# A change to a kernel

A Trainium2 kernel in raw Bass for eight cores. Each change is traced through the code before it is run; then its result is given, and at the end why.

## The inputs

From the reference program:

~~~python
D_MODEL = 1024
BATCH = 32
SEQ = 2048
DEPTH = 1
MIX_WIDTH = D_MODEL
POOL_WIDTH = MIX_WIDTH // 2
POOL_WINDOWS = (2, 4, 8, 16)
POOL_GROUPS = len(POOL_WINDOWS)
POOL_CH = POOL_WIDTH // POOL_GROUPS
SGU_WIDTH = MIX_WIDTH - POOL_WIDTH
SGU_HEADS = 4
SGU_HD = SGU_WIDTH // SGU_HEADS
CHUNK = 128
IN_COLS = POOL_WIDTH + 2 * SGU_WIDTH
D_FF = int(math.ceil((8 * D_MODEL / 3) / 256) * 256)
LN_EPS = 1e-5
DEEPNORM_ALPHA = float((2.0 * DEPTH) ** 0.25)
DEEPNORM_BETA = float((8.0 * DEPTH) ** -0.25)
kernel_name = "hybrid_pool_sgu_deepnorm_layer"
def setup_inputs(seed: int = 0) -> dict:
    key = jax.random.key(seed)
    ks = jax.random.split(key, 16)
    f32 = jnp.float32
    def nrm(k, shape, scale):
        return jax.random.normal(k, shape, f32) * scale
    return {
        "x": jax.random.normal(ks[0], (BATCH, SEQ, D_MODEL), f32),
        "w_in": nrm(ks[1], (DEPTH, D_MODEL, IN_COLS), D_MODEL ** -0.5),
        "pool_w": nrm(ks[2], (DEPTH, POOL_GROUPS, POOL_CH, POOL_CH), POOL_CH ** -0.5),
        "pool_scale": 1.0 + nrm(ks[3], (DEPTH, POOL_WIDTH), 0.1),
        "sgu_ln_g": 1.0 + nrm(ks[4], (DEPTH, SGU_WIDTH), 0.01),
        "sgu_ln_b": nrm(ks[5], (DEPTH, SGU_WIDTH), 0.01),
        "sgu_w": nrm(ks[6], (DEPTH, SGU_HEADS, CHUNK, CHUNK), CHUNK ** -0.5),
        "sgu_b": 1.0 + nrm(ks[7], (DEPTH, SGU_HEADS, CHUNK), 0.01),
        "w_out": nrm(ks[8], (DEPTH, MIX_WIDTH, D_MODEL), MIX_WIDTH ** -0.5 * DEEPNORM_BETA),
        "ln1_g": 1.0 + nrm(ks[9], (DEPTH, D_MODEL), 0.01),
        "ln1_b": nrm(ks[10], (DEPTH, D_MODEL), 0.01),
        "w_gate_up": nrm(ks[11], (DEPTH, D_MODEL, 2 * D_FF), D_MODEL ** -0.5),
        "w_down": nrm(ks[12], (DEPTH, D_FF, D_MODEL), D_FF ** -0.5 * DEEPNORM_BETA),
        "ln2_g": 1.0 + nrm(ks[13], (DEPTH, D_MODEL), 0.01),
        "ln2_b": nrm(ks[14], (DEPTH, D_MODEL), 0.01),
    }
~~~

## The kernel

This version passes the check below. Parts that the changes do not touch are left out, as marked.

~~~python
import numpy as np
from contextlib import ExitStack
import concourse.bass as bass
import concourse.mybir as mybir
from concourse.bass_utils import run_bass_kernel_spmd
F32 = mybir.dt.float32
F16 = mybir.dt.float16
AF = mybir.ActivationFunctionType
ALU = mybir.AluOpType
N_CORES = 8
D = 1024
SEQ = 2048
TOK = 4 * SEQ
T = 1024
NT = TOK // T
# ... lines 16 to 25 left out
    def up(self, event):
        self.value += self.step
        self.when[event] = self.value
        return self.sem, self.step
    def at(self, event):
        return self.sem, self.when.get(event, 1)
class Banks:
    def __init__(self, full, free):
        self.full, self.free, self.bank = full, free, {}
    def room(self, b):
        return self.free[b].sem, self.full[b].value
    def fill(self, b, event):
        self.bank[event] = b
        return self.full[b].up(event)
# ... lines 40 to 43 left out
    def emptied(self, event):
        b = self.bank.get(event, 0)
        return self.free[b].sem, self.full[b].at(event)[1]
# ... lines 47 to 49 left out
    def wait_ge(self, sem, value):
        if value > self.passed.get(id(sem), 0):
            self.passed[id(sem)] = value
            self.engine.wait_ge(sem, value)
class Rehearsal:
    def then_inc(self, sem, step):
        return self
    def wait_ge(self, sem, value):
        return self
# ... lines 59 to 62 left out
IN_SLOT = {0: 1, 1: 2, 4: 3, 5: 4, 2: 5, 3: 6}
OUT_SLOT = (4, 5, 6, 0)
PHASES = (0, 1, 4, 5, 3, 6, 2)
DN_BLOCK = {0: 0, 1: 1, 2: 2, 5: 3, 3: 4, 4: 5, 6: 6}
XB, YB = (5, 6, 7, 4), (0, 1, 2, 3)
PLAIN_BANKS = (5, 6, 7, 4, 0, 1, 2, 3)
PLAIN = tuple((dh, k0, min(k0 + 2, NH)) for dh in range(2) for k0 in range(0, NH, 2))
KPARTS = ((0, 4), (4, 8), (8, 11))
# ... lines 71 to 74 left out
A_HALF = NJ * 1024
# ... lines 76 to 90 left out
def build_nc():
# ... lines 92 to 95 left out
    xT_d = din("xT", [NT, 2, 128, 4096])
    w_in_d = din("w_in", [6, 128, 2048])
# ... lines 98 to 101 left out
    sbB_d = din("sgu_bB", [128, 512])
# ... lines 103 to 121 left out
    with ExitStack() as es:
        def sb(name, shape, dt):
            return es.enter_context(nc.sbuf_tensor("sb_" + name, list(shape), dt))
        aR = sb("a", [128, 2 * NJ * 512], F16)
        hT = sb("hT", [128, 7 * 2048], F16)
        H = sb("h", [128, 12, D], F32)
        M = sb("mix", [128, 8, T], F16)
        XS = sb("xs", [128, 8192], F16)
        ring = sb("ring", [128, 7 * 2048], F16)
        g1B = sb("g1B", [128, D], F32)
        b1B = sb("b1B", [128, D], F32)
        g2B = sb("g2B", [128, D], F32)
        b2B = sb("b2B", [128, D], F32)
        Bsg = sb("Bsg", [128, 4, 128], F32)
        wsT = sb("wsT", [128, 4, 128], F16)
        ident = sb("ident", [128, 128], F16)
        g1T = sb("g1T", [128, 8], F32)
        b1T = sb("b1T", [128, 8], F32)
        sgT = sb("sgT", [128, 4], F32)
        scaleT = sb("scaleT", [128, 4], F32)
        cw = sb("cw", [128, 4, 16], F32)
        halo = sb("halo", [128, 4, 16], F16)
        ylast = sb("ylast", [128, 4], F32)
        nhalf = sb("nhalf", [128, 8], F32)
        st = sb("st", [128, 24, 8], F32)
        stv = sb("stv", [128, 8, 12], F32)
        junk = sb("junk", [128, D], F16)
        ps = es.enter_context(nc.psum_tensor("ps", [128, 8, 512], F32))
# ... lines 150 to 153 left out
        def landed(name):
            return signal(name, 16)
        banks = Banks([signal(f"bank{b}_full") for b in range(8)], [signal(f"bank{b}_free") for b in range(8)])
        plain_used = signal("plain_weights_used")
        ring_in = [landed(f"ring{s}_loaded") for s in range(7)]
        ring_cast = [landed(f"ring{s}_cast") for s in range(7)]
# ... lines 160 to 165 stand in the diff
        const_in = {n: landed("const_" + n) for n in (
            "ident", "sgT", "scaleT", "cw", "g1T", "b1T", "sguw", "mask", "sb", "bs", "poolw", "outp", "outs",
            "g1B", "b1B", "g2B", "b2B")}
        in_out = [landed(f"win{c}_stored") for c in range(6)]
        wout_out = [landed(f"wout{q}_stored") for q in range(4)]
        prep_in = [landed(f"prep{i}_loaded") for i in range(2)]
        prep_out = [landed(f"prep{i}_stored") for i in range(2)]
# ... lines 173 to 178 left out
        v_pool = signal("dve_pooled")
# ... lines 180 to 182 left out
        v_sgu = signal("dve_gated")
# ... lines 184 to 193 left out
        def hv(region, byte_lo, n):
            return region[:, byte_lo // 2: byte_lo // 2 + n]
        xp = hv(aR, XP_O, 4 * XP_W).rearrange("p (g t) -> p g t", g=4)
        yv = fv(aR, Y_O, T)
        uv = hv(aR, U_O, 4 * T).rearrange("p (h t) -> p h t", h=4)
        zv = hv(aR, Z_O, 8 * 512).rearrange("p (b c) -> p b c", b=8)
        z16 = [hv(aR, i * 2048, D) for i in range(4)] + [hv(hT, 24576, D), hv(hT, 26624, D), hv(aR, A_HALF, D),
                                                        hv(aR, A_HALF + 2048, D)]
        Xh = [XS[:, h * 4096:(h + 1) * 4096].rearrange("p (k t) -> p k t", k=8) for h in range(2)]
        foldW = hv(hT, 20480, 4096).rearrange("p (d g c) -> p d g c", d=2, g=4)
        wsg = H[:, 8:10, :].rearrange("p a c -> p (a c)").bitcast(F16).rearrange("p (d h c) -> p d h c", d=2, h=4)
        woutp = H[:, 10:12, :].rearrange("p a c -> p (a c)").bitcast(F16)
        poolw16 = hv(hT, 9216, 512)
        def rw(s, lo=0, hi=2048):
            return ring[:, s * 2048 + lo: s * 2048 + hi]
        def blk(s, i, n=1):
            return ring[:, s * 3584 + i * 512: s * 3584 + (i + n) * 512]
        def hTv(n, k0=0, k1=4):
            return hT[:, HB[n] * 2048 + k0 * 512: HB[n] * 2048 + k1 * 512]
        def av(half, j):
            return hv(aR, half * A_HALF + j * 1024, 512)
        def gv(b):
            return fv(hT, 12288 + (b % 4) * 2048, 512)
# ... lines 217 to 219 left out
        def tensor(e):
            w = Waits(e)
            turn = [0]
            def next_bank():
                turn[0] += 1
# ... lines 225 to 248 stand in the diff
                                   start=k == 0, stop=k == 7, skip_group_check=True)
                ins.then_inc(*banks.fill(bank, (kind, mt, c, half)))
            def transposes(mt, half, n):
                k = TR_ORDER[n]
                bank = next_bank()
                w.wait_ge(*banks.room(bank))
                w.wait_ge(*const_in["ident"].at(0))
                w.wait_ge(*a_z.at((mt, half * 4 + 3)))
                pv = ps[:, bank, :].bitcast(F16)
# ... lines 258 to 264 stand in the diff
                w.wait_ge(*banks.room(bank))
                for h in range(4):
# ... lines 267 to 272 stand in the diff
                    for g in range(4):
                        bank = next_bank()
                        w.wait_ge(*banks.room(bank))
                        o = g * 1024 + dh * 512
                        e.matmul(ps[:, bank, :], lhsT=poolw16[:, g * 128:(g + 1) * 128], rhs=woutp[:, o:o + 512], start=True,
# ... lines 278 to 297 stand in the diff
                                transposes(prev, done // 8, done % 8)
                                done += 1
            def gate(mt, half, h, bank):
                w.wait_ge(*v_z.at((mt, half * 4 + 3)))
                w.wait_ge(*v_set.at("wsT"))
                w.wait_ge(*banks.room(bank))
                for q in range(4):
# ... lines 305 to 333 stand in the diff
                                      5: (3, "T1", j % 3, False), 7: (4, "T3", 3, True), 3: (6, "B22", j % 3, False),
                                      4: (5, "T4", 3, False)}[name]
                w.wait_ge(*banks.room(bank))
                if i in (0, 1, 5) or mt > 1:
# ... lines 338 to 340 left out
                if j == 0:
                    if of[0] == "B":
                        for k in range(4):
                            w.wait_ge(*banks.emptied(("tr", mt, int(of == "B22"), k + (0 if of == "B11" else 4))))
# ... lines 345 to 348 left out
                for k in range(4):
                    ins = e.matmul(ps[:, bank, :], lhsT=wv[:, k, :], rhs=h[:, k, :], start=first and k == 0, stop=k == 3,
                                   skip_group_check=True)
                ins.then_inc(*banks.fill(bank, ("gu", mt, j, name)))
            def gate_up_stage(mt, down):
                gated = 0
                for name, j in gu_order():
                    product(mt, name, j)
                    if name in (2, 3) and mt < LAST and gated < 8 and j + (name == 3) >= 3:
                        gate(mt + 1, gated // 4, gated % 4, 5 + gated % 3)
                        gated += 1
                    if j + (name not in (1, 2, 6)) == NJ:
                        next(down)
            def down_phase(mt, at):
                prod = PHASES[at]
                of = {0: (aR, A11), 1: (aR, A12), 4: (aR, A11), 5: (aR, A21), 3: (hT, E1), 6: (aR, A22), 2: (aR, A12)}[prod]
                fill = XB if at % 2 == 0 else YB
                first = at in (0, 1, 3)
                for k0, k1 in KPARTS if at == 0 else ((0, NH),):
                    for i in range(4):
                        bank = fill[i]
                        if k0 == 0:
                            w.wait_ge(*banks.room(bank))
                        if at == 0:
                            w.wait_ge(*v_gu.at(("a1", mt, k1 - 1)))
                        elif at == 1:
                            w.wait_ge(*v_gu.at(("a1", mt, NJ - 1)))
                        elif at == 5:
# ... lines 377 to 379 left out
                        for k in range(k0, k1):
                            if k % 4 == 0:
                                w.wait_ge(*ring_in[dn_slot(at * 3 + k // 4)].at(("dn", mt, at * 3 + k // 4)))
                            ins = e.matmul(ps[:, bank, :], lhsT=hv(of[0], of[1] + k * 1024 + i * 256, 128),
                                           rhs=rw(dn_slot(at * 3 + k // 4), (k % 4) * 512, (k % 4 + 1) * 512),
                                           start=first and k == 0, stop=k == NH - 1, skip_group_check=True)
                        if k1 == NH:
                            ins.then_inc(*banks.fill(bank, ("dn", mt, prod, i)))
# ... lines 388 to 391 left out
            def plain_down_stage():
                for g, (dh, k0, k1) in enumerate(PLAIN):
                    s = dn_slot(g)
                    n = k1 - k0
                    rv = rw(s, 0, n * 1024).rearrange("p (k b c) -> p k b c", k=n, b=2)
                    for b in range(8):
                        bank = PLAIN_BANKS[b]
                        if k0 == 0:
                            w.wait_ge(*banks.room(bank))
                        w.wait_ge(*ring_cast[s].at(("plain", g, n - 1)))
                        for k in range(k0, k1):
                            for x in range(2):
                                f = k + NH * (x if dh == 0 else 1 - x)
                                w.wait_ge(*v_gu.at((("a1", "a2")[b // 4], 0, f)))
                                ins = e.matmul(ps[:, bank, :], lhsT=hv(aR, (b // 4) * A_HALF + f * 1024 + (b % 4) * 256, 128),
                                               rhs=rv[:, k - k0, x, :], start=k == 0 and x == 0, stop=k == NH - 1 and x == 1,
                                               skip_group_check=True)
                        if k1 == NH:
                            ins.then_inc(*banks.fill(bank, ("dn", 0, dh, b)))
                        elif b == 7:
# ... lines 412 to 419 stand in the diff
                down = plain_down_stage() if mt == 0 else down_stage(mt)
                gate_up_stage(mt, down)
                for _ in down:
# ... lines 423 to 430 left out
        def scalar(e):
            w = Waits(e)
            def v_gelu(mt, b):
# ... lines 434 to 436 left out
                elif mt == 1:
                    w.wait_ge(*v_z.at((0, b + 4)))
                e.activation(out=gv(b), in_=ps[:, b, :], func=AF.Gelu).then_inc(*banks.empty(("v", mt, b)))
            def xp_copy(mt, g, half):
                key = ("xp", mt, g, half)
                w.wait_ge(*banks.filled(key))
                e.activation(out=xp[:, g, 16 + half * 512:528 + half * 512], in_=ps[:, banks.bank.get(key, 0), :],
                             func=AF.Copy).then_inc(*banks.empty(key))
            def u_gelu(mt, c, half):
                key = ("u", mt, c, half)
                w.wait_ge(*banks.filled(key))
                e.activation(out=uv[:, c, half * 512:half * 512 + 512], in_=ps[:, banks.bank.get(key, 0), :],
                             func=AF.Gelu).then_inc(*banks.empty(key))
            def transposed(mt, half, n):
                k = TR_ORDER[n]
                key = ("tr", mt, half, k)
                w.wait_ge(*banks.filled(key))
                w.wait_ge(*const_in["g1T"].at(0))
                w.wait_ge(*const_in["b1T"].at(0))
                to = ("B11", "T3")[half] if k < 4 else ("B21", "B22")[half]
                pv = ps[:, banks.bank.get(key, 0), :].bitcast(F16)
# ... lines 458 to 472 left out
            def folded():
                for dh in range(2):
                    for g in range(4):
                        key = ("fold", dh, g)
                        w.wait_ge(*banks.filled(key))
                        e.activation(out=foldW[:, dh, g, :], in_=ps[:, banks.bank.get(key, 0), :],
# ... lines 479 to 501 left out
            def gate_up_stage(mt):
                for name, j in gu_order():
# ... lines 504 to 508 left out
                    if name == 1:
                        w.wait_ge(*banks.filled(key))
                        e.activation(out=s1, in_=ps[:, bank, :], func=AF.Copy).then_inc(*banks.empty(key))
                    elif name == 2:
                        w.wait_ge(*banks.emptied(key))
# ... lines 514 to 516 left out
                    elif name == 6:
                        w.wait_ge(*banks.filled(key))
                        if j >= 2:
                            w.wait_ge(*banks.emptied(("gu", mt, j - 2, 4)))
                        e.activation(out=s2, in_=ps[:, bank, :], func=AF.Copy).then_inc(*banks.empty(key))
                    elif name == 5:
                        w.wait_ge(*banks.filled(key))
                        if j >= 2:
                            w.wait_ge(*banks.emptied(("gu", mt, j - 2, 7)))
                        e.activation(out=s4, in_=ps[:, bank, :], func=AF.Copy).then_inc(*banks.empty(key))
                    elif name == 3:
# ... lines 528 to 530 left out
                        e.activation(out=l2, in_=ps[:, bank, :], func=AF.Silu).then_inc(*banks.empty(key))
# ... lines 532 to 550 left out
        def vector(e):
            w = Waits(e)
            def setup():
                w.wait_ge(*const_in["sguw"].at(0))
                w.wait_ge(*const_in["mask"].at(0))
                e.tensor_tensor(out=wsT[:].rearrange("p h t -> p (h t)"), in0=fv(hT, 0, 512), in1=fv(hT, 2048, 512),
                                op=ALU.mult).then_inc(*v_set.up("wsT"))
                w.wait_ge(*const_in["poolw"].at(0))
                w.wait_ge(*const_in["scaleT"].at(0))
                for g in range(4):
                    e.tensor_scalar(out=poolw16[:, g * 128:(g + 1) * 128], in0=fv(hT, 7168, 512)[:, g * 128:(g + 1) * 128],
                                    scalar1=scaleT[:, g:g + 1], scalar2=1.0 / WINDOWS[g], op0=ALU.mult,
                                    op1=ALU.mult).then_inc(*v_set.up(("poolw", g)))
            def bias_table():
                w.wait_ge(*banks.filled(("bsg",)))
                w.wait_ge(*const_in["bs"].at(0))
                e.tensor_tensor(out=Bsg[:].rearrange("p h t -> p (h t)"), in0=ps[:, banks.bank.get(("bsg",), 0), :],
                                in1=fv(hT, 5120, 512), op=ALU.add).then_inc(*banks.empty(("bsg",)))
            def v_stats(mt, b):
                w.wait_ge(*banks.emptied(("v", mt, b)))
# ... lines 571 to 573 left out
            def v_normal(mt, b):
                w.wait_ge(*p_vrstd.at((mt, b // 2)))
                e.tensor_scalar(out=zv[:, b, :], in0=gv(b), scalar1=stv[:, b, 6:7], scalar2=stv[:, b, 9:10],
                                op0=ALU.subtract, op1=ALU.mult).then_inc(*v_z.up((mt, b)))
            def pooled(mt, g):
                width = WINDOWS[g]
                odd = mt % 2
                w.wait_ge(*banks.emptied(("xp", mt, g, 0)))
                w.wait_ge(*banks.emptied(("xp", mt, g, 1)))
                w.wait_ge(*p_halo.at(("pad", mt, g)))
                if odd:
                    w.wait_ge(*v_pool.at(("last", mt - 1, g)))
                if g:
                    w.wait_ge(*v_pool.at((mt, g - 1)))
                e.tensor_tensor_scan(out=yv, data0=xp[:, g, 16:1040], data1=xp[:, g, 16 - width:1040 - width],
                                     initial=ylast[:, g:g + 1] if odd else 0.0, op0=ALU.add,
                                     op1=ALU.subtract).then_inc(*v_pool.up(("scan", mt, g)))
                w.wait_ge(*v_pool.at(("scan", mt, g)))
                if not odd:
                    e.tensor_copy(out=ylast[:, g:g + 1], in_=yv[:, T - 1:T]).then_inc(*v_pool.up(("last", mt, g)))
                    w.wait_ge(*const_in["cw"].at(0))
                    e.tensor_tensor(out=yv[:, 0:16], in0=yv[:, 0:16], in1=cw[:, g, :],
                                    op=ALU.mult).then_inc(*v_pool.up(("start", mt, g)))
                    w.wait_ge(*v_pool.at(("start", mt, g)))
                e.scalar_tensor_tensor(out=M[:, g, :], in0=xp[:, g, 16:1040], scalar=-float(width), in1=yv, op0=ALU.mult,
                                       op1=ALU.add).then_inc(*v_pool.up((mt, g)))
            def token_sums(mt, a):
                for n, x, y in (("T1", "T3", "B11"), ("T2", "B22", "T1"), ("T3", "B22", "T3"), ("T4", "B21", "T2")):
                    if n == "T1":
                        for k in (a, a + 1, a + 4, a + 5):
                            w.wait_ge(*banks.emptied(("tr", mt, 0, k)))
                            w.wait_ge(*banks.emptied(("tr", mt, 1, k)))
                    elif n in ("T2", "T4"):
                        w.wait_ge(*v_tsum.at((mt, "T1" if n == "T2" else "T2", a)))
                    if n == "T4":
# ... lines 609 to 626 stand in the diff
            def residual(mt, b, dh, key, scale, total_row):
                hh = H[:, row_slot(mt, b), dh * 512:(dh + 1) * 512]
                accum = {} if total_row is None else {"accum_out": st[:, total_row, dh:dh + 1]}
                w.wait_ge(*banks.filled(key))
                e.scalar_tensor_tensor(out=hh, in0=hh, scalar=scale, in1=ps[:, banks.bank.get(key, 0), :], op0=ALU.mult,
                                       op1=ALU.add, **accum).then_inc(*banks.empty(key))
            def mean(of, mt, b, row, keys):
                for key in keys:
                    w.wait_ge(*banks.emptied(key))
                e.tensor_scalar(out=st[:, row, 2:3], in0=st[:, row, 0:1], scalar1=st[:, row, 1:2], scalar2=-1.0 / D,
                                op0=ALU.add, op1=ALU.mult).then_inc(*v_mean.up((of, mt, b)))
            def affine(of, mt, b):
# ... lines 639 to 641 left out
                w.wait_ge(*const_in["g1B" if of == 1 else "g2B"].at(0))
                w.wait_ge(*const_in["b1B" if of == 1 else "b2B"].at(0))
# ... lines 644 to 646 left out
                e.scalar_tensor_tensor(out=H[:, s, :], in0=H[:, s, :], scalar=st[:, row, 2:3], in1=gB[:], op0=ALU.add,
                                       op1=ALU.mult).then_inc(*v_aff.up(("half", of, mt, b)))
                yield
                w.wait_ge(*p_rstd.at((of, mt, b // 4)))
                w.wait_ge(*v_aff.at(("half", of, mt, b)))
# ... lines 652 to 656 left out
                    yield from affine(of, mt, b)
            def input_stage(mt, prev, spare):
                for b in range(8):
                    v_stats(mt, b)
# ... lines 661 to 676 stand in the diff
                    token_sums(prev, 0)
                    token_sums(prev, 2)
            def output_stage(mt, spare):
                for n in range(16):
                    dh, b = n // 4 % 2, n // 8 * 4 + n % 4
                    row = (mt % 2) * 8 + b
                    if dh == 0:
                        w.wait_ge(*rows_in[row_slot(mt, b)].at((mt, b)))
                    residual(mt, b, dh, ("out", mt, b, dh), ALPHA, row)
                    if dh == 1:
# ... lines 687 to 712 left out
            def gate_up_stage(mt, spare):
# ... lines 714 to 716 left out
                gates = 0
                for name, j in gu_order():
                    q = j % 2
                    s1, s2, s4 = fv(XS, S1O + q * 2048, 512), fv(XS, S2O + q * 2048, 512), fv(XS, S4O + q * 2048, 512)
                    l1, l2 = hv(XS, SL1O + q * 1024, 512), hv(XS, SL2O + q * 1024, 512)
                    a1, a2 = av(0, j), av(1, j)
                    key = ("gu", mt, j, name)
                    if name == 2:
                        w.wait_ge(*banks.filled(key))
                        w.wait_ge(*banks.emptied(("gu", mt, j, 1)))
                        e.tensor_tensor(out=s1, in0=ps[:, 4, :], in1=s1, op=ALU.add).then_inc(*banks.empty(key))
                    elif name == 7:
                        w.wait_ge(*banks.filled(key))
                        w.wait_ge(*banks.emptied(("gu", mt, j, 5)))
                        e.tensor_tensor(out=a2, in0=ps[:, 3, :], in1=s4, op=ALU.add).then_inc(*banks.empty(key))
                        if mt <= 1 and j + 2 < NJ:
                            weight_sums(mt, j + 2)
                        elif mt > 1 and (j < 2 or j >= 6):
                            next(spare, None)
                    elif name == 3:
                        w.wait_ge(*banks.emptied(key))
                        w.wait_ge(*banks.emptied(("gu", mt, j, 7)))
                        e.tensor_tensor(out=a2, in0=a2, in1=l2, op=ALU.mult).then_inc(*v_gu.up(("a2", mt, j)))
                    elif name == 4:
                        w.wait_ge(*banks.filled(key))
                        w.wait_ge(*banks.emptied(("gu", mt, j, 6)))
                        if j == 12 and mt < LAST and mt % 2:
                            w.wait_ge(*p_halo.at(("halo", mt + 1, 3)))
                        e.tensor_tensor(out=a1, in0=ps[:, 3, :], in1=s2, op=ALU.add).then_inc(*banks.empty(key))
                        w.wait_ge(*banks.emptied(key))
                        w.wait_ge(*a_gu.at(("l1", mt, j)))
                        e.tensor_tensor(out=a1, in0=a1, in1=l1, op=ALU.mult).then_inc(*v_gu.up(("a1", mt, j)))
                        if mt == 1 and j % 2 == 0:
                            down_sums(j // 2)
# ... lines 751 to 756 stand in the diff
                    pass
            def hidden_sum(mt, prod, out, in0, in1, op):
                for f0, f1 in KPARTS:
                    n = (f1 - f0) * 512
                    o = f0 * 1024
                    ins = e.tensor_tensor(out=hv(out[0], out[1] + o, n), in0=hv(in0[0], in0[1] + o, n),
                                          in1=hv(in1[0], in1[1] + o, n), op=op)
                    ins.then_inc(*v_asum.up((mt, prod) if f1 == NH else (mt, prod, f0)))
            def down_stage(mt):
# ... lines 766 to 769 left out
                hidden_sum(mt, 3, (hT, E1), (aR, A21), (aR, A22), ALU.add)
# ... lines 771 to 775 left out
                hidden_sum(mt, 4, (aR, A11), (hT, E1), (aR, A11), ALU.subtract)
                w.wait_ge(*v_asum.at((mt, 4)))
                for i in range(4):
                    w.wait_ge(*banks.emptied(("dn", mt, 0, i)))
# ... lines 780 to 785 left out
                for i in range(4):
                    w.wait_ge(*banks.emptied(("dn", mt, 5, i)))
                    residual(mt, 4 + i, 1, ("dn", mt, 3, i), 1.0, 20 + i)
                for i in range(4):
                    w.wait_ge(*banks.emptied(("dn", mt, 4, i)))
# ... lines 791 to 800 left out
            def plain_down_stage():
                for b in range(8):
                    w.wait_ge(*v_aff.at((1, 0, b)))
                for dh in range(2):
                    for b in range(8):
                        residual(0, b, dh, ("dn", 0, dh, b), ALPHA, 16 + b)
                for b in (4, 5, 6, 7, 0, 1, 2, 3):
                    mean(2, 0, b, 16 + b, [("dn", 0, 0, b), ("dn", 0, 1, b)])
                return affines(2, 0, (4, 5, 6, 7, 0, 1, 2, 3))
            def chain(first, second):
                yield from first
# ... lines 812 to 819 stand in the diff
                early = affines(2, mt - 1, range(4)) if mt > 1 else nothing
                gate_up_stage(mt, chain(early, affines(1, mt, range(8))))
                late = plain_down_stage() if mt == 0 else down_stage(mt)
                if mt < LAST:
# ... lines 824 to 834 left out
        def gpsimd(e):
# ... lines 836 to 861 left out
            def pad(mt, g):
# ... lines 863 to 866 left out
                else:
                    e.memset(xp[:, g, 0:16], 0.0).then_inc(*p_halo.up(("pad", mt, g)))
                    w.wait_ge(*banks.emptied(("xp", mt, g, 1)))
# ... lines 870 to 875 left out
            def load_x(mt, half):
                e.dma_start(out=XS[:, half * 4096:half * 4096 + 2048],
                            in_=xT_d[mt, half, :, 0:2048]).then_inc(*x_in[half * 2].up(mt))
                e.dma_start(out=XS[:, half * 4096 + 2048:half * 4096 + 4096],
# ... lines 880 to 885 stand in the diff
                    w.wait_ge(*banks.filled(("gu", 0, j - 4, 4)))
                    w.wait_ge(*gu_out[s][0].at((0, j - 4)))
                else:
# ... lines 889 to 893 left out
            def load_plain(g):
                dh, k0, k1 = PLAIN[g]
# ... lines 896 to 900 left out
                elif PLAIN[g - 7][2] == NH:
# ... lines 902 to 904 left out
                rv = rw(s, 0, (k1 - k0) * 1024).rearrange("p (k b c) -> p k b c", k=k1 - k0, b=2)
                for k in range(k0, k1):
                    e.dma_start(out=rv[:, k - k0, :, :],
                                in_=w_dn_d[k, :, 2 * dh:2 * dh + 2, :]).then_inc(*ring_cast[s].up(("plain", g, k - k0)))
            def load_prep(k):
                if k < 2:
                    for b in range(4):
                        w.wait_ge(*rows_out[b].at((0, b)))
                else:
# ... lines 914 to 933 stand in the diff
            w.wait_ge(*banks.filled(("u", 0, 3, 1)))
            load_x(1, 0)
            load_x(1, 1)
# ... lines 937 to 947 left out
            for mt in range(NT):
                if mt == 0:
                    for j in range(4, NJ):
                        load_gate_up(j)
                    for g in range(12):
                        load_plain(g)
                        if g == 6:
                            w.wait_ge(*v_gu.at(("a1", 0, NJ - 1)))
                            load_x(2, 0)
                            load_x(2, 1)
                elif mt + 2 < NT:
                    w.wait_ge(*v_gu.at(("a1", mt, NJ - 1)))
                    w.wait_ge(*banks.filled(("dn", mt, PHASES[2], 0)))
                    load_x(mt + 2, 0)
                    w.wait_ge(*banks.filled(("dn", mt, PHASES[4], 0)))
                    load_x(mt + 2, 1)
# ... lines 964 to 973 left out
        def sync(e):
            w = Waits(e)
            def const(name, dst, src):
                e.dma_start(out=dst, in_=src).then_inc(*const_in[name].up(0))
            def load_row(mt, b):
# ... lines 979 to 981 left out
                elif mt == 1 and b < 4:
# ... lines 983 to 985 left out
                elif mt == 2 and b < 4:
# ... lines 987 to 992 left out
            def store_row(mt, b):
                s = row_slot(mt, b)
                r0 = mt * T + b * 128
# ... lines 996 to 1002 stand in the diff
                if c in (0, 1, 4):
                    if mt == 2:
                        w.wait_ge(*banks.filled(("dn", 0, 1, 7)))
                    else:
                        w.wait_ge(*banks.filled(("dn", mt - 2, PHASES[6], 3)))
                else:
                    w.wait_ge(*banks.filled(("out", mt - 1, 7, 1 if c == 3 else 0)))
                w.wait_ge(*in_out[c].at(0))
                e.dma_start(out=rw(s), in_=scr_in[c]).then_inc(*ring_in[s].up(("in", mt, c)))
            def load_out(mt, q):
                s = OUT_SLOT[q]
# ... lines 1014 to 1021 left out
                e.dma_start(out=rw(s), in_=scr_out[q]).then_inc(*ring_in[s].up(("out", mt, q)))
            def load_down(mt, i):
                s = dn_slot(i)
                at, part = i // 3, i % 3
                k0, k1 = KPARTS[part]
# ... lines 1027 to 1034 left out
                if mt == 1:
                    for k in range(k0, k1):
                        w.wait_ge(*prep_out[k % 2].at(k))
                e.dma_start(out=rw(s, 0, (k1 - k0) * 512),
                            in_=scr_dn[DN_BLOCK[PHASES[at]], :, k0 * 512:k1 * 512]).then_inc(*ring_in[s].up(("dn", mt, i)))
            def gate_up_room(mt, j):
                if j >= 4:
                    w.wait_ge(*banks.filled(("gu", mt, j - 4, 4)))
                elif mt < LAST:
# ... lines 1044 to 1074 left out
                w.wait_ge(*v_wsum.at((1, j, 6)))
                e.dma_start(out=scr_gu[j, :, 3072:3584], in_=blk(s, 6)).then_inc(*gu_out[s][3].up((1, j)))
            def store_prep(k):
                for i in (4, 5, 3, 6):
# ... lines 1079 to 1085 stand in the diff
            const("sguw", fv(hT, 0, 512).rearrange("p (h t) -> p h t", h=4), sguwT_d)
            const("mask", fv(hT, 2048, 512).rearrange("p (h t) -> p h t", h=4), maskT_d)
            const("sgT", sgT[:], sgT_d)
            const("bs", fv(hT, 5120, 512).rearrange("p (h t) -> p h t", h=4), bsB_d)
# ... lines 1090 to 1095 left out
            for dh in range(2):
                for g in range(4):
                    w.wait_ge(*banks.emptied(("fold", dh, g)))
                e.dma_start(out=scr_out[dh * 2], in_=foldW[:, dh].rearrange("p g c -> p (g c)")).then_inc(*wout_out[dh * 2].up(0))
                w.wait_ge(*const_in["outs"].at(0))
                e.dma_start(out=scr_out[dh * 2 + 1], in_=wsg[:, dh].rearrange("p h c -> p (h c)")).then_inc(*wout_out[dh * 2 + 1].up(0))
# ... lines 1102 to 1106 left out
            for mt in range(NT):
# ... lines 1108 to 1127 left out
                elif 1 < mt < LAST:
# ... lines 1129 to 1135 left out
                if mt < LAST:
# ... lines 1137 to 1140 left out
                    if mt + 2 < NT:
                        load_in(mt + 2, 0)
                        load_in(mt + 2, 1)
# ... lines 1144 to 1147 left out
                    if mt + 2 < NT:
                        load_in(mt + 2, 4)
                        for c in (5, 2, 3):
                            load_in(mt + 2, c)
# ... lines 1152 to 1242 left out
~~~

## The check

Each version is built for the chip and then run in the instruction-level simulator with its race detector on. The run must end, and the outputs must be finite and agree with the reference within bounds. A version can fail by a data race, a semaphore race, a deadlock, NaN or inf, wrong values, a read of memory that it has not written, or a refusal by the build. The simulator fills memory that was never written with NaN and refuses most reads of bytes that still belong to an earlier tile. The race detector takes semaphore waits and drains, with what follows from them, as order. Queue order serves between TensorE's matmuls and transposes, except in the row-tile case below; on another engine it does not order a compute instruction's write after an earlier compute instruction's read, whatever the distance. It also counts as data races, when nothing orders them, two engines on one PSUM bank and 32-partition quadrant, reads included; two matmuls from different row tiles of one tiling mode into one bank and quadrant; and two Pool instructions in which different Q7 cores both read or both write the same 16 partitions, the cores being counted from each operand's start partition. A wait on an engine's compute instruction covers its earlier compute instructions. Most reads of SBUF or PSUM bytes last written under another tensor's name are refused, padding included.

## Change 1, to the kernel above

~~~diff
--- before.py
+++ after.py
@@ -160,6 +160,7 @@
         gu_cast = [[landed(f"gu{s}_cast{p}") for p in range(2)] for s in range(4)]
         gu_in = [[landed(f"gu{s}_loaded{p}") for p in range(2)] for s in range(4)]
         gu_out = [[landed(f"gu{s}_stored{p}") for p in range(4)] for s in range(4)]
+        first_in = [landed(f"first{k}_cast") for k in range(8)]
         x_in = [landed(f"x{i}_loaded") for i in range(4)]
         rows_in = [landed(f"row{s}_loaded") for s in range(12)]
         rows_out = [landed(f"row{s}_stored") for s in range(12)]
@@ -225,24 +226,34 @@
                 return (turn[0] - 1) % 8
             def weights_in(mt, c):
                 return (ring_cast if mt < 2 else ring_in)[IN_SLOT[c]].at(("in", 0 if mt == 1 else mt, c))
-            def v_block(mt, b, bank, k0=0, k1=8):
-                if k0 == 0:
-                    w.wait_ge(*banks.room(bank))
-                for k in range(k0, k1):
+            def v_product(mt, b, k):
+                return e.matmul(ps[:, b, :], lhsT=Xh[b // 4][:, k, (b % 4) * 128:(b % 4) * 128 + 128],
+                                rhs=rw(IN_SLOT[k // 4], (k % 4) * 512, (k % 4) * 512 + 512), start=k == 0, stop=k == 7,
+                                skip_group_check=True)
+            def v_block(mt, b):
+                w.wait_ge(*banks.room(b))
+                for k in range(8):
                     if k % 4 == 0:
-                        w.wait_ge(*weights_in(mt, k // 4))
+                        if mt > 1:
+                            w.wait_ge(*weights_in(mt, k // 4))
                         w.wait_ge(*x_in[(b // 4) * 2 + k // 4].at(mt))
-                    ins = e.matmul(ps[:, bank, :], lhsT=Xh[b // 4][:, k, (b % 4) * 128:(b % 4) * 128 + 128],
-                                   rhs=rw(IN_SLOT[k // 4], (k % 4) * 512, (k % 4) * 512 + 512), start=k == 0, stop=k == 7,
-                                   skip_group_check=True)
-                if k1 == 8:
-                    ins.then_inc(*banks.fill(bank, ("v", mt, b)))
+                    ins = v_product(mt, b, k)
+                ins.then_inc(*banks.fill(b, ("v", mt, b)))
+            def first_v():
+                for k in range(8):
+                    w.wait_ge(*first_in[k].at("w"))
+                    w.wait_ge(*first_in[k].at("x"))
+                    for b in range(8):
+                        ins = v_product(0, b, k)
+                        if k == 7:
+                            ins.then_inc(*banks.fill(b, ("v", 0, b)))
             def channels(mt, kind, c, half):
                 chunk = c // 2 + (4 if kind == "xp" else 2)
                 bank = next_bank()
                 w.wait_ge(*banks.room(bank))
                 w.wait_ge(*weights_in(mt, chunk))
-                w.wait_ge(*x_in[half * 2 + 1].at(mt))
+                if mt:
+                    w.wait_ge(*x_in[half * 2 + 1].at(mt))
                 wv = rw(IN_SLOT[chunk]).rearrange("p (k c) -> p k c", k=8)
                 for k in range(8):
                     ins = e.matmul(ps[:, bank, :], lhsT=wv[:, k, (c % 2) * 128:(c % 2) * 128 + 128], rhs=Xh[half][:, k, :],
@@ -258,7 +269,7 @@
                 for q in range(4):
                     ins = e.transpose(pv[:, q * 128:(q + 1) * 128], z16[half * 4 + q][:, k * 128:(k + 1) * 128], ident[:])
                 ins.then_inc(*banks.fill(bank, ("tr", mt, half, k)))
-            def setup():
+            def bias_products():
                 bank = next_bank()
                 w.wait_ge(*const_in["sb"].at(0))
                 w.wait_ge(*v_set.at("wsT"))
@@ -267,6 +278,7 @@
                     ins = e.matmul(ps[:, bank, h * 128:(h + 1) * 128], lhsT=hv(hT, 4096, 512)[:, h * 128:(h + 1) * 128],
                                    rhs=wsT[:, h, :], start=True, stop=True, skip_group_check=True)
                 ins.then_inc(*banks.fill(bank, ("bsg",)))
+            def fold_products():
                 w.wait_ge(*v_set.at(("poolw", 3)))
                 w.wait_ge(*const_in["outp"].at(0))
                 for dh in range(2):
@@ -278,20 +290,20 @@
                                  stop=True, skip_group_check=True).then_inc(*banks.fill(bank, ("fold", dh, g)))
             def input_stage(mt, prev):
                 if mt == 0:
-                    for k0 in (0, 4):
-                        for b in range(4):
-                            v_block(mt, b, b, k0, k0 + 4)
-                    for b in range(4, 8):
-                        v_block(mt, b, b)
+                    first_v()
                 else:
                     for b in range(8):
-                        v_block(mt, b, b)
+                        v_block(mt, b)
                 turn[0] = 0
                 done = 0
                 for n in range(16):
+                    if mt == 0 and n == 8:
+                        bias_products()
+                        for m in range(8):
+                            gate(0, m // 4, m % 4, next_bank())
                     channels(mt, "xp" if n < 8 else "u", n % 8 // 2, n % 2)
                     if mt == 0 and n == 11:
-                        setup()
+                        fold_products()
                     if prev is not None and n >= 3:
                         for _ in range(1 if n < 9 else 2):
                             if done < 16:
@@ -305,29 +317,42 @@
                     ins = e.matmul(ps[:, bank, q * 128:(q + 1) * 128], lhsT=zv[:, half * 4 + q, h * 128:(h + 1) * 128],
                                    rhs=wsT[:, h, :], start=True, stop=True, skip_group_check=True)
                 ins.then_inc(*banks.fill(bank, ("sg", mt, h, half)))
+            def output_chain(mt, b, dh, bank, ks):
+                if ks[0] == 0 or mt == 0 and ks[0] == 4:
+                    w.wait_ge(*banks.room(bank))
+                for k in ks:
+                    if mt == 0:
+                        wk = foldW[:, dh, k, :] if k < 4 else wsg[:, dh, k - 4, :]
+                    else:
+                        wk = rw(OUT_SLOT[dh * 2 + k // 4], (k % 4) * 512, (k % 4) * 512 + 512)
+                    ins = e.matmul(ps[:, bank, :], lhsT=M[:, k, b * 128:(b + 1) * 128], rhs=wk, start=k == (0 if mt else 4),
+                                   stop=k == (7 if mt else 3), skip_group_check=True)
+                if ks[-1] == (7 if mt else 3):
+                    ins.then_inc(*banks.fill(bank, ("out", mt, b, dh)))
+            def first_output_stage():
+                w.wait_ge(*const_in["outs"].at(0))
+                for half in range(2):
+                    chains = [(n, half * 4 + n % 4, n // 4) for n in range(8)]
+                    w.wait_ge(*v_sgu.at((0, 3, half)))
+                    for bank, b, dh in chains:
+                        output_chain(0, b, dh, bank, range(4, 8))
+                    w.wait_ge(*v_pool.at((0, 3)))
+                    for bank, b, dh in chains:
+                        for g in range(4):
+                            w.wait_ge(*banks.emptied(("fold", dh, g)))
+                        output_chain(0, b, dh, bank, range(4))
             def output_stage(mt):
+                if mt == 0:
+                    first_output_stage()
+                    return
                 turn[0] = 0
                 for n in range(16):
                     dh, b = n // 4 % 2, n // 8 * 4 + n % 4
-                    bank = next_bank()
-                    w.wait_ge(*banks.room(bank))
                     w.wait_ge(*v_sgu.at((mt, 3, b // 4)))
                     w.wait_ge(*v_pool.at((mt, 3)))
-                    if mt == 0:
-                        for g in range(4):
-                            w.wait_ge(*banks.emptied(("fold", dh, g)))
-                        w.wait_ge(*const_in["outs"].at(0))
-                    else:
-                        w.wait_ge(*ring_in[OUT_SLOT[dh * 2]].at(("out", mt, dh * 2)))
-                        w.wait_ge(*ring_in[OUT_SLOT[dh * 2 + 1]].at(("out", mt, dh * 2 + 1)))
-                    for k in range(8):
-                        if mt == 0:
-                            wk = foldW[:, dh, k, :] if k < 4 else wsg[:, dh, k - 4, :]
-                        else:
-                            wk = rw(OUT_SLOT[dh * 2 + k // 4], (k % 4) * 512, (k % 4) * 512 + 512)
-                        ins = e.matmul(ps[:, bank, :], lhsT=M[:, k, b * 128:(b + 1) * 128], rhs=wk, start=k == 0,
-                                       stop=k == 7, skip_group_check=True)
-                    ins.then_inc(*banks.fill(bank, ("out", mt, b, dh)))
+                    w.wait_ge(*ring_in[OUT_SLOT[dh * 2]].at(("out", mt, dh * 2)))
+                    w.wait_ge(*ring_in[OUT_SLOT[dh * 2 + 1]].at(("out", mt, dh * 2 + 1)))
+                    output_chain(mt, b, dh, next_bank(), range(8))
             def product(mt, name, j):
                 s = j % 4
                 i, of, bank, first = {1: (0, "B11", j % 3, True), 2: (1, "B21", 4, True), 6: (2, "T2", j % 3, False),
@@ -412,8 +437,6 @@
                             ins.then_inc(*plain_used.up(g))
                         yield
             input_stage(0, None)
-            for n in range(8):
-                gate(0, n // 4, n % 4, n % 8)
             output_stage(0)
             input_stage(1, 0)
             for mt in range(NT):
@@ -609,18 +632,19 @@
                         w.wait_ge(*banks.filled(("tr", mt, 1, 7)))
                     e.tensor_tensor(out=hTv(n, a, a + 2), in0=hTv(x, a, a + 2), in1=hTv(y, a, a + 2),
                                     op=ALU.subtract).then_inc(*v_tsum.up((mt, n, a)))
-            def gated(mt, h, half):
+            def mixed(mt, h, half):
                 key = ("sg", mt, h, half)
-                mv = M[:, 4 + h, half * 512:half * 512 + 512]
                 w.wait_ge(*banks.filled(key))
                 w.wait_ge(*const_in["sgT"].at(0))
                 if mt == 0:
                     w.wait_ge(*banks.emptied(("bsg",)))
-                e.scalar_tensor_tensor(out=mv.rearrange("p (q t) -> p q t", q=4),
+                e.scalar_tensor_tensor(out=M[:, 4 + h, half * 512:half * 512 + 512].rearrange("p (q t) -> p q t", q=4),
                                        in0=ps[:, banks.bank.get(key, 0), :].rearrange("p (q t) -> p q t", q=4),
                                        scalar=sgT[:, h:h + 1], in1=Bsg[:, h:h + 1, :].broadcast_to([128, 4, 128]),
                                        op0=ALU.mult, op1=ALU.add).then_inc(*banks.empty(key))
-                w.wait_ge(*banks.emptied(key))
+            def gated(mt, h, half):
+                mv = M[:, 4 + h, half * 512:half * 512 + 512]
+                w.wait_ge(*banks.emptied(("sg", mt, h, half)))
                 w.wait_ge(*banks.emptied(("u", mt, h, half)))
                 e.tensor_tensor(out=mv, in0=mv, in1=uv[:, h, half * 512:half * 512 + 512],
                                 op=ALU.mult).then_inc(*v_sgu.up((mt, h, half)))
@@ -661,16 +685,23 @@
                     if b % 2 == 1 and b > 1:
                         v_normal(mt, b - 3)
                         v_normal(mt, b - 2)
+                v_normal(mt, 6)
+                v_normal(mt, 7)
                 if mt == 0:
                     setup()
-                v_normal(mt, 6)
-                v_normal(mt, 7)
                 for g in range(4):
                     pooled(mt, g)
+                    if mt == 0 and g == 0:
+                        bias_table()
+                    if mt == 0 and g < 2:
+                        for h in range(4):
+                            mixed(0, h, g)
+                    elif mt == 0 and g == 2:
+                        for half in range(2):
+                            for h in range(4):
+                                gated(0, h, half)
                     for _ in range(2):
                         next(spare, None)
-                if mt == 0:
-                    bias_table()
                 for _ in spare:
                     pass
                 if prev is not None:
@@ -751,6 +782,7 @@
                         if j >= 6:
                             next(spare, None)
                     if name in (2, 3) and mt < LAST and gates < 8 and j + (name == 3) >= 3:
+                        mixed(mt + 1, gates % 4, gates // 4)
                         gated(mt + 1, gates % 4, gates // 4)
                         gates += 1
                 for _ in spare:
@@ -812,8 +844,6 @@
                 yield from second
             nothing = iter(())
             input_stage(0, None, nothing)
-            for n in range(8):
-                gated(0, n % 4, n // 4)
             output_stage(0, nothing)
             input_stage(1, 0, nothing)
             for mt in range(NT):
@@ -880,6 +910,11 @@
                             in_=xT_d[mt, half, :, 2048:4096]).then_inc(*x_in[half * 2 + 1].up(mt))
             def load_in(c):
                 e.dma_start(out=rw(IN_SLOT[c]), in_=w_in_d[c]).then_inc(*ring_cast[IN_SLOT[c]].up(("in", 0, c)))
+            def load_first(k):
+                e.dma_start(out=rw(IN_SLOT[k // 4], k % 4 * 512, k % 4 * 512 + 512),
+                            in_=w_in_d[k // 4, :, k % 4 * 512:k % 4 * 512 + 512]).then_inc(*first_in[k].up("w"))
+                e.dma_start(out=XS[:].rearrange("p (h c) -> p h c", h=2)[:, :, k * 512:k * 512 + 512],
+                            in_=xT_d[0, :, :, k * 512:k * 512 + 512].rearrange("h p c -> p h c")).then_inc(*first_in[k].up("x"))
             def load_gate_up(j):
                 s = j % 4
                 if j >= 4:
@@ -914,20 +949,22 @@
                     w.wait_ge(*prep_out[k % 2].at(k - 2))
                 e.dma_start(out=prep(k, 0, 4), in_=w_dn_d[k].rearrange("p b c -> p (b c)")).then_inc(*prep_in[k % 2].up(k))
             e.memset(nhalf[:], -0.5).then_inc(*p_set.up(0))
-            load_in(0)
-            e.dma_start(out=XS[:, 0:2048], in_=xT_d[0, 0, :, 0:2048]).then_inc(*x_in[0].up(0))
-            load_in(1)
-            e.dma_start(out=XS[:, 2048:4096], in_=xT_d[0, 0, :, 2048:4096]).then_inc(*x_in[1].up(0))
-            w.wait_ge(*ring_cast[IN_SLOT[0]].at(("in", 0, 0)))
-            load_x(0, 1)
+            for k in range(8):
+                if k > 2:
+                    w.wait_ge(*first_in[k - 3].at("w"))
+                    w.wait_ge(*first_in[k - 3].at("x"))
+                load_first(k)
+            w.wait_ge(*first_in[5].at("x"))
             load_in(4)
-            w.wait_ge(*ring_cast[IN_SLOT[1]].at(("in", 0, 1)))
+            w.wait_ge(*first_in[6].at("x"))
             load_in(5)
-            w.wait_ge(*x_in[1].at(0))
+            w.wait_ge(*first_in[7].at("x"))
             load_in(2)
+            w.wait_ge(*ring_cast[IN_SLOT[4]].at(("in", 0, 4)))
+            e.dma_start(out=hv(hT, 4096, 512), in_=sbB_d).then_inc(*const_in["sb"].up(0))
+            load_in(3)
+            w.wait_ge(*ring_cast[IN_SLOT[5]].at(("in", 0, 5)))
             e.dma_start(out=woutp.rearrange("p (g c) -> p g c", g=4), in_=w_outp_d).then_inc(*const_in["outp"].up(0))
-            load_in(3)
-            e.dma_start(out=hv(hT, 4096, 512), in_=sbB_d).then_inc(*const_in["sb"].up(0))
             e.dma_start(out=wsg, in_=w_outs_d).then_inc(*const_in["outs"].up(0))
             e.dma_start(out=ident[:], in_=ident_d).then_inc(*const_in["ident"].up(0))
             stage_stats(0)
@@ -996,7 +1033,12 @@
                 w.wait_ge(*v_aff.at((2, mt, b)))
                 e.dma_start(out=out_d[r0:r0 + 128, :], in_=H[:, s, :]).then_inc(*rows_out[s].up((mt, b)))
             def store_in(c):
-                w.wait_ge(*ring_cast[IN_SLOT[c]].at(("in", 0, c)))
+                if c < 2:
+                    for k in range(c * 4, c * 4 + 4):
+                        w.wait_ge(*first_in[k].at("w"))
+                        w.wait_ge(*first_in[k].at("x"))
+                else:
+                    w.wait_ge(*ring_cast[IN_SLOT[c]].at(("in", 0, c)))
                 e.dma_start(out=scr_in[c], in_=rw(IN_SLOT[c])).then_inc(*in_out[c].up(0))
             def load_in(mt, c):
                 s = IN_SLOT[c]
@@ -1079,7 +1121,7 @@
                     w.wait_ge(*v_prep.at((k, i)))
                 e.dma_start(out=scr_dn[:, :, k * 512:(k + 1) * 512].rearrange("i p c -> p i c"),
                             in_=prep(k, 0, 7).rearrange("p (i c) -> p i c", i=7)).then_inc(*prep_out[k % 2].up(k))
-            w.wait_ge(*ring_cast[IN_SLOT[0]].at(("in", 0, 0)))
+            w.wait_ge(*first_in[6].at("x"))
             const("scaleT", scaleT[:], scaleT_d)
             const("poolw", fv(hT, 7168, 512).rearrange("p (g c) -> p g c", g=4), poolwT_d)
             const("cw", cw[:], cw_d)
~~~

### Trace

**Step 1. The diff, hunk by hunk.**
- Semaphores: adds `first_in`, eight `landed` semaphores (step 16).
- PE v products: `v_product`, `v_block` and `first_v`. Tile 0 runs k outermost over banks 0..7. `v_block` waits for weights only when `mt > 1`; `channels` drops its x wait for tile 0.
- PE: `setup` splits into `bias_products` and `fold_products`. The gates of tile 0 move in front of channel n = 8.
- PE output: `output_chain` and `first_output_stage`, with k order 4..7 then 0..3 for tile 0.
- DVE: `gated` splits into `mixed` and `gated`. `setup`, `bias_table`, `mixed` and `gated` are reordered in tile 0.
- Pool: `load_first` replaces the first loads, paced by waits on `first_in`; constant loads are reordered.
- SP: `store_in` and the constants wait on `first_in`.

**Step 2. Shapes of `load_first`.** For k = 5 the weights go to `rw(2, 512, 1024)` from `w_in_d[1, :, 512:1024]`, which `v_product` reads as `rw(IN_SLOT[1], 512, 1024)`. The x DMA writes `[128, 2, 512]` at column 2560 of each half, which is `Xh[h][:, 5, :]`. Over k = 0..7 every byte of slots 1 and 2 and of XS is written. The cast is issued from Pool, where the Trainium skill allows a cast.

**Step 3. Counts on `first_in[k]`.** The increments are `first_in[k].up("w")` and then `first_in[k].up("x")`. `landed` has step 16 and `up` adds the step, so `when["w"] = 16` and `when["x"] = 32` on one semaphore. Both DMAs are issued back to back by Pool, with no wait between them.

PE does `w.wait_ge(*first_in[k].at("w"))`. `Waits` has passed 0 for that semaphore, so a real wait for 16 is issued, followed by one for 32. Is the wait for 16 met only by the weight DMA? Each DMA adds 16 in sixteen separate +1 writes as its engines finish. The Trainium skill's DMA page says that with two DMAs in flight on one semaphore, increments of the later one can fill the count of the earlier one. So the value 16 can come from any mixture of w and x. Nothing orders the x increments after this wait: Pool issues x without waiting for w.

The data stay safe, since 32 requires both DMAs and the matmuls follow the wait for 32. The wait for 16 is nevertheless one that different increments can meet. The same holds for Pool's waits at k = 3..7 on `first_in[k - 3]` and for the `store_in` loop on SP, where the semaphore may or may not already be at 32. This stays open for the last step.

**Step 4. How the kernel's other shared counts behave.** `load_plain` also sends several DMAs to `ring_cast[s]`, but its reader waits only at `("plain", g, n - 1)`, the full count. `gu_cast`, `gu_out` and `x_in` have a semaphore per part. Only `first_in` gets a wait at a partial count with a second DMA in flight.

**Step 5. Dropped waits.** For `mt == 1`, `v_block` reads slots 1 and 2. PE has already passed 32 on all eight `first_in`, which covers them. `x_in` now first counts tile 1, so `at(1)` is 16, taken from the same recorded events. `load_x(1, 0)` waits for `("u", 0, 3, 1)`, the last channel product (n = 15), after every PE read of XS.

**Step 6. Bank rotation in tile 0.** After `turn[0] = 0`, xp takes banks 0..7 and bsg takes 0. The gates take 1..7 and 0, and u n = 8..11 takes 1..4. The folds take 5, 6, 7, 0, 1, 2, 3, 4, and u n = 12..15 takes 5, 6, 7, 0. Each fill waits for `banks.room`, so no bank is overwritten while occupied. `first_v` has no such wait, but it is the first use, when room asks for 0.

**Step 7. A cycle between PE and DVE?** `bias_products` needs `wsT`, which DVE's `setup` gives after `v_normal(0, 7)`; neither needs a later PE product. Gate 7 in bank 0 needs `bias_table`, which follows `pooled(0, 0)`, whose xp channels were issued earlier. u n = 8 in bank 1 needs `mixed(0, 0, 0)`, placed right after `bias_table`. Fold bank 5 needs `mixed(0, 0, 1)`, after `pooled(0, 1)`. DVE's `gated` needs u n = 15, which follows the folds; these need `poolw16` and `outp`, not `pooled(0, 3)`. ScalarE's order is partly left out. From the printed parts no cycle appears.

**Step 8. M and the split `gated`.** `mixed` writes M and increments the bank's free count. `gated` first waits on `banks.emptied(("sg", ...))`, which orders its read of M. It then waits for u. In `gate_up_stage` both are called in turn, so the former sequence stands there.

**Step 9. First output.** The chain for (b, dh) starts with k = 4 (`start=k == 4`), adds 5..7 and then 0..3, and stops at 3. Eight chains sit in eight different banks, so no start clears another chain's bits. Half 0 waits for `v_sgu.at((0, 3, 0))` before k 4..7 and `v_pool.at((0, 3))` before k 0..3. Half 1 waits for room in each bank, freed by `residual` in the same (dh, b) order. `foldW` is read after all four folds of that dh are emptied, and `wsg` after `outs`.

**Step 10. Overlap of `foldW` with `z16`.** `foldW[:, 1]` begins at byte 24576 of hT, where `z16[4]` lies. ScalarE's `normalise` of rows 4..7, which writes `z16`, waits for `p_rstd` of group 1. The lines that form that group's statistics are left out; PE's last foldW read is for row 7, in that same group. No fault is shown.

**Step 11. Weighing.** Data order, banks and accumulation close on printed waits. What remains is step 3: `first_in[k].at("w")` waits for 16 on a semaphore that two unordered DMAs raise. It is met at the first product, k = 0, on every run. The later wait for 32 protects values, so wrong numbers are not expected; the expected objection is a semaphore race. The doubt is whether the detector takes two DMAs from one Pool queue as ordered, which the DMA page denies. The forecast is a semaphore race at the first weight wait.

Verdict before the run: it fails with a semaphore race (chance of passing: 30 in 100).

### Result

The version failed with a semaphore race.

~~~text
SemaphoreRace: Pool (I-22806) waits for semaphore $163 first0_cast >= 16, which can be met by Pool (I-22800) (incremented it to 16) and also by Pool (I-22801) (incremented it to 32): on hardware the wait may pass after either.
~~~

## Trying a fix

Step 3 found it. `first0_cast` is `first_in[0]`; I-22800 is `up("w")` to 16, I-22801 `up("x")` to 32, and I-22806 is Pool's wait at k = 3. The patch makes every reader, on PE, Pool and SP alike, ask only for 32.

~~~diff
--- before.py
+++ after.py
@@ -242,5 +242,4 @@
             def first_v():
                 for k in range(8):
-                    w.wait_ge(*first_in[k].at("w"))
                     w.wait_ge(*first_in[k].at("x"))
                     for b in range(8):
@@ -952,5 +951,4 @@
             for k in range(8):
                 if k > 2:
-                    w.wait_ge(*first_in[k - 3].at("w"))
                     w.wait_ge(*first_in[k - 3].at("x"))
                 load_first(k)
@@ -1036,5 +1034,4 @@
                 if c < 2:
                     for k in range(c * 4, c * 4 + 4):
-                        w.wait_ge(*first_in[k].at("w"))
                         w.wait_ge(*first_in[k].at("x"))
                 else:
~~~

Each `first_in[k]` receives exactly two increments of 16, so a wait for 32 can be met only by both. No printed wait for 16 remains on it, and every reader keeps its wait for the full count. No count or buffer changes. The risk is a second fault in the reordered first tile, in ScalarE's left-out order or in the overlap of `foldW` with `z16`; no printed line shows one, so a pass is likely. Chance of passing: 85 in 100.

The patched version passed the check.

The run confirms that the reported semaphore race is gone and that no other fault lay behind it in the simulator (the patched version was not run on a chip). Each engine still stops for 32 before its next use, as before, so the patch only quiets the check: the program does the same. It gives up no overlap and no part of the change. The three hunks were not tested apart, and no further printed place needs mending.

## Why change 1 failed

The rule that decides is in the message, and the Trainium skill's DMA page supports it: the engines of a DMA finish independently and post +1 each, so a later DMA in flight on one semaphore can fill an earlier one's count. Here the x increments are ordered neither after the reported wait for 16 nor after the weight increments that it counts. Before the change these weight and x loads had separate semaphores, `ring_cast` and `x_in`. By the code the early pass exposes no stale byte. A chip run of either version: not run.

The trace in hindsight. The forecast was right. Step 3 decided it, with the Pool and SP copies of the wait named beside PE's.

Step 11 forecasts the race "at the first weight wait", by which it means PE's at the first product; the message names Pool's, which the loop issues at k = 3. The cause is the same.

Step 3 goes too far for SP, whose body first waits for `first_in[6].at("x")`. `Waits` then drops the k = 6 wait for 16. Pool issues load 6 only after it has waited for 32 on `first_in[0]` to `first_in[3]`, so those four are already at 32.

The result settles Step 11's doubt about the detector: the increments of these two DMAs from the one Pool queue are not taken as ordered. The patched version, which keeps the bank rotation, split gates and output order, also bears out Steps 6 to 9 in the simulator. Step 10 rested on left-out statistics lines, and Step 7 partly on ScalarE's, so Step 11's "Data order, banks and accumulation close on printed waits" says too much.

To carry over. When a change puts two DMAs on one semaphore, check for every wait for the first DMA's count that the second's increments are ordered after that wait or after the first's increments. If they are ordered after neither, and earlier waits or drains do not already prove to the waiting engine the count that it asks for, the wait should ask for the full total, each DMA have its own semaphore, or the second be issued only after a wait for the first; left as it is, it is a semaphore race even if a full wait follows.
